# A change to a kernel

A Trainium2 kernel in raw Bass. Each change is traced through the code before it is run; then its result is given, and at the end why.

## The inputs

From the reference program:

~~~python
D_MODEL = 1024
BATCH = 1
SEQ = 256
DEPTH = 2
HEAD_DIM = 64
ATTN_WIDTH = D_MODEL // 2
ATTN_HEADS = ATTN_WIDTH // HEAD_DIM
KV_HEADS = 2
GROUP = ATTN_HEADS // KV_HEADS
IDX_HEADS = 16
IDX_DIM = 64
INDEX_TOPK = 256
Q_BLOCK = 128
CONV_WIDTH = D_MODEL // 4
CONV_KERNEL = 31
POOL_WIDTH = D_MODEL // 4
POOL_GROUPS = 4
POOL_GROUP_DIM = POOL_WIDTH // POOL_GROUPS
POOL_WINDOWS = (2, 4, 8, 16)
POOL_PAD = max(POOL_WINDOWS)
MIX_WIDTH = ATTN_WIDTH + CONV_WIDTH + POOL_WIDTH
D_FF = 4 * D_MODEL
PLE_DIM = 256
ROPE_THETA = 500000.0
ROPE_DIM = HEAD_DIM // 4
MAX_POS_OFFSET = 1024
NORM_EPS = 1e-6
LN_EPS = 1e-5
IN_SIZES = (
    ATTN_WIDTH,
    KV_HEADS * HEAD_DIM,
    KV_HEADS * HEAD_DIM,
    IDX_HEADS * IDX_DIM,
    IDX_DIM,
    IDX_HEADS,
    2 * CONV_WIDTH,
    POOL_WIDTH,
)
IN_WIDTH = int(sum(IN_SIZES))
IN_SPLITS = [int(v) for v in np.cumsum(IN_SIZES)[:-1]]
CHUNK = 64
EPS = 1e-6
LRU_WIDTH = D_MODEL
LRU_BLOCKS = 16
LRU_CONV = 4
LRU_C = 8.0
def setup_inputs(seed=0):
    out = dict(first_inputs(seed))
    for name, value in second_inputs(seed + 1).items():
        if name != "x":
            out[name + "_2"] = value
    return out
def setup_inputs(seed=0):
    import zlib
    import numpy as np
    out = dict(_drawn_inputs(seed))
    spreads = {}
    factors = {'conv_ln_b': 3.102,
     'ffn1_pre_g_2': 5.729,
     'ffn1_post_g_2': 8.0,
     'mix_pre_g_2': 2.745,
     'lru_conv_b_2': 5.661,
     'lru_b_a_2': 64.0,
     'lru_b_x_2': 64.0,
     'mix_post_g_2': 5.007,
     'ffn2_pre_g_2': 7.332,
     'ffn2_post_g_2': 26.484}
    for name, (base, spread) in spreads.items():
        noise = np.random.default_rng([zlib.crc32(name.encode()), seed]).standard_normal(out[name].shape)
        drawn = base * np.exp(spread * noise) if base else spread * noise
        out[name] = __import__('jax').numpy.asarray(drawn.astype(out[name].dtype))
    for name, factor in factors.items():
        out[name] = (out[name] * factor).astype(out[name].dtype)
    return out
~~~

## The kernel

This version passes the check below. Parts that the changes do not touch are left out, as marked.

~~~python
import math
from collections import Counter
import numpy as np
P = 128
S = 256
D = 1024
# ... lines 7 to 14 stand in the diff
FFN2_TILES = FFN2 // P
EPS = 1e-6
# ... lines 17 to 33 left out
OFF = -1.0e30
# ... lines 35 to 42 stand in the diff
        seq += [("down", j), ("up", j + 7)]
# ... lines 44 to 51 stand in the diff
    seq += [("xa", 0), ("v", 4), ("v", 5), ("xa", 1), ("v", 6), ("v", 7), ("xa", 2), ("xa", 3)]
    for j in range(4):
        seq += [("q", j), ("k", j)]
# ... lines 55 to 58 left out
    for gate, prod in (("ga", "lru"), ("gc", "sco")):
        for f in range(2):
            seq += [(gate, 2 * f), (gate, 2 * f + 1), (prod, 2 * f), (prod, 2 * f + 1)]
# ... lines 62 to 68 stand in the diff
class Count:
    def __init__(self, sem):
        self.sem, self.n = sem, 0
class Line:
    def __init__(self, eng, own):
        self.eng, self.own, self.latest = eng, own, None
    def do(self, ins, count=None, by=1):
        count = count or self.own
        ins.then_inc(count.sem, by)
        count.n += by
        self.latest = count
        return count.n
    def settle(self):
        if self.latest is not None:
            self.eng.wait_ge(self.latest.sem, self.latest.n)
class Bank:
    def __init__(self):
        self.free = None
    def take(self, pe, sem, value):
        if self.free is not None:
            pe.wait_ge(*self.free)
        self.free = (sem, value)
def build(nc, a, out):
# ... lines 92 to 94 left out
    f32, f32r, i32 = mybir.dt.float32, mybir.dt.float32r, mybir.dt.int32
# ... lines 96 to 102 stand in the diff
                at = place[0]
                place[0] += -(-int(np.prod(shape[1:])) * 4 // 32) * 32
                assert place[0] <= 229344, (name, place[0])
            assert at + int(np.prod(shape[1:])) * 4 <= 229344, name
            return nc.alloc_sbuf_tensor_at(name, shape, dtype, offset=at)
        UNIT = S * 4
        raw = sb("raw", 0, shape=[P, RAW, CHUNK])
        whi = sb("whi", 0, f32r, shape=[P, RING, CHUNK])
        wlo = sb("wlo", 0, f32r, shape=[P, RING, CHUNK])
        H = sb("H", 0, shape=[P, 2, D])
        xhl = sb("xhl", 0, f32r, shape=[P, KT, 2, S])
        xhi, xlo = xhl[:, :, 0, :], xhl[:, :, 1, :]
        R0 = place[0]
        bhl = sb("bhl", 0, f32r, shape=[P, 2, 32, S])
        bhi, blo = bhl[:, 0, :, :], bhl[:, 1, :, :]
        def unit(n):
            return R0 + n * UNIT
        FH = sb("FH", 0, at=unit(48), shape=[P, 4, 512])
# ... lines 121 to 140 left out
        ident = cst[:, 0:P]
# ... lines 142 to 180 left out
        junk1 = sb("junk1", 0, at=unit(20), shape=[P, 512])
        ang, turns, posf, ysin, ycos = (sb(n, 1, at=unit(56 + k)) for k, n in
# ... lines 183 to 189 stand in the diff
        Rg = sb("Rg", 8, at=unit(8))
        V = sb("V", 0, at=unit(16), shape=[P, 2, 2048])
# ... lines 192 to 198 left out
        XN2 = sb("XN2", 0, at=unit(22), shape=[P, D])
        junk2 = sb("junk2", 0, at=unit(26), shape=[P, 512])
# ... lines 201 to 214 stand in the diff
        def wide(t, u=0, n=8):
# ... lines 216 to 220 left out
        def quad(t):
            return t.rearrange("p (a n) -> p a n", n=P)
        def fcol(fb):
            return slice(fb * 512, (fb + 1) * 512)
        def cols(t):
            return slice(t * P, (t + 1) * P)
        def s1(L, name, j=0):
            return L * B1["end"] + B1[name] + j
        def s2(L, name, j=0):
            return LAYERS * B1["end"] + L * B2["end"] + AT2[name, j]
        def acc_bank(t, fb):
# ... lines 232 to 234 left out
            def nxt(name, by=1):
                seen[name] += by
                eng.wait_ge(sem[name], seen[name])
            nxt.seen = seen
            return nxt
        with nc.Block() as block:
            @block.sync
# ... lines 242 to 253 stand in the diff
                    for n in range(first, end):
                        k = PIECES * L + n
                        if n >= TAP_RING:
                            sp.wait_ge(sem["tap_used"], k - TAP_RING + 1)
                        sp.dma_start(tapw[n % TAP_RING][:, :, :].rearrange("p a n -> p (a n)"),
                                     a["taps"][k * P:(k + 1) * P, :]).then_inc(sem[f"tap_in{n % TAP_RING}"], 16)
                def load_par1(L):
                    sp.dma_start(par1[:, :], a["par1"][L * P:(L + 1) * P, :]).then_inc(sem["par_in"], 16)
                    sp.dma_start(PT[:, :, :].rearrange("p a n -> p (a n)"),
                                 a["p"][L * P:(L + 1) * P, :]).then_inc(sem["p_in"], 16)
                sp.dma_start(H[:, 0, :], a["x"][0:P, :]).then_inc(sem["x_in0"], 16)
                load_gain(1, 0)
                sp.dma_start(cst[:, 0:P], a["consts"][:, 0:P]).then_inc(sem["cst_in"], 16)
                load(0)
                sp.wait_ge(sem["g_in1"], 16)
                sp.dma_start(H[:, 1, :], a["x"][P:2 * P, :]).then_inc(sem["x_in1"], 16)
                sp.wait_ge(sem["w_in0"], 16)
                load(1)
                sp.dma_start(cst[:, K["freqs"]:], a["consts"][:, K["freqs"]:]).then_inc(sem["pos_in"], 16)
                sp.dma_start(pos1[:, :], a["pos1"]).then_inc(sem["pos_in"], 16)
                load(2)
                sp.dma_start(cst[:, P:K["freqs"]], a["consts"][:, P:K["freqs"]]).then_inc(sem["cst2_in"], 16)
                for L in range(LAYERS):
                    for s in range(s1(L, "inp"), s1(L, "end")):
# ... lines 278 to 281 left out
                        if s == 7:
                            load_gain(0, 1)
                            sp.dma_start(posi[:, :], a["pos2"]).then_inc(sem["posi_in"], 16)
                        if s == s1(L, "inp", 9):
                            sp.wait_ge(sem["xn_ready"], 8 * L + 4)
# ... lines 287 to 292 left out
                                sp.wait_ge(sem["split_free"], s1(L - 1, "ple") + 1)
# ... lines 294 to 300 left out
                            sp.wait_ge(sem["xn_ready"], 8 * L + 8)
# ... lines 302 to 314 left out
                            sp.wait_ge(sem["split_free"], s1(LAYERS - 1, "ple") + 1)
                            sp.dma_start(par2[:, 0:P2["end"]], a["par2"][L * P:(L + 1) * P, :]).then_inc(sem["par_in"], 16)
                            sp.wait_ge(sem["xn_ready"], 20 + 12 * L)
# ... lines 318 to 321 left out
                            sp.wait_ge(sem["xn_ready"], 24 + 12 * L)
# ... lines 323 to 330 left out
                                sp.wait_ge(sem["xn_ready"], 28 + 12 * L)
# ... lines 332 to 337 left out
                        sp.dma_start(out[:, t, fcol(fb)], H[:, t, fcol(fb)]).then_inc(sem["out_done"], 16)
                sp.wait_ge(sem["out_done"], 64)
            @block.gpsimd
            def _(pool):
# ... lines 342 to 362 left out
                for L in range(LAYERS):
                    if L:
                        pool.wait_ge(sem["split_free"], s1(L - 1, "ple") + 1)
# ... lines 366 to 369 left out
                    if L == 0:
                        pool.wait_ge(sem["cst2_in"], 16)
# ... lines 372 to 394 left out
                        post(t)
# ... lines 396 to 404 stand in the diff
                    for hd in range(RET_HEADS):
                        nxt("oq", 2)
# ... lines 407 to 417 left out
            def _(act):
                line = Line(act, Count(sem["act_own"]))
# ... lines 420 to 426 stand in the diff
                        n = at[0]
                        s, k = divmod(n, 2)
# ... lines 429 to 436 stand in the diff
                def sq_y(t, bank, last, junk, scale=1.0 / 32):
# ... lines 438 to 473 left out
                act.wait_ge(sem["x_in0"], 16)
# ... lines 475 to 478 left out
                act.wait_ge(sem["x_in1"], 16)
# ... lines 480 to 595 left out
                            act.wait_ge(sem["par_in"], 16 * (L + 1))
# ... lines 597 to 629 left out
                            act.wait_ge(sem["fa"], 2 * L + b + 1)
# ... lines 631 to 683 left out
                for L in range(LAYERS):
                    def ffn(name):
                        s0, m = s2(L, name + "first"), FFN_AT[L, name]
                        for n, (kind, j) in enumerate(ffn2_order()):
                            s = s0 + n
                            if kind == "first":
                                if j == 0:
                                    act.wait_ge(sem["fa"], 2 * m + 1)
                                    do(act.activation(tS[:, 0, :], ub[:, 0, :], ACT.Silu), counts["fg"])
                                    prep(s0 + 4)
                                elif j == 1:
                                    used(s0 + 1)
                                    do(act.activation(tS[:, 1, :], ub[:, 1, :], ACT.Silu), counts["fg"])
                                    prep(s0 + 5)
                                elif j == 3:
                                    first_hi(((0, 0),))
                            elif kind == "up":
                                used(s)
                                do(act.activation(units(tS[:, j % 2, :]), ub[:, 2 * (j % 2):2 * (j % 2) + 2, 0:S],
                                                  ACT.Copy), counts["a_out"])
                                prep(s + 3)
                                nxt("us")
                                do(act.activation(tS[:, j % 2, 0:S], tX[:, j % 2, 0:S], ACT.Silu), counts["act_out"])
                                nxt("hx")
# ... lines 708 to 720 stand in the diff
                                prep(end + 2)
                            sq_y(t, acc_bank, end, junk2, scale)
# ... lines 723 to 770 left out
                    act.wait_ge(sem["par_in"], 16 * (LAYERS + L + 1))
# ... lines 772 to 855 left out
            def _(dve):
                line = Line(dve, Count(sem["dve_own"]))
                do, settle, nxt = line.do, line.settle, waiter(dve)
# ... lines 859 to 865 stand in the diff
                    while at[0] <= 2 * min(upto, TOTAL - 1) + half_:
# ... lines 867 to 875 stand in the diff
                    gains_seen[slot] += 1
                    dve.wait_ge(sem[f"g_in{slot}"], 16 * gains_seen[slot])
# ... lines 878 to 928 left out
                    do(dve.tensor_scalar(yc, pf, -1.0, math.pi / 2, ALU.mult, ALU.add), counts["sin_in"])
# ... lines 930 to 939 left out
                    dve.wait_ge(sem["posi_in"], 16)
# ... lines 941 to 944 left out
                dve.wait_ge(sem["x_in0"], 16)
# ... lines 946 to 949 left out
                dve.wait_ge(sem["x_in1"], 16)
# ... lines 951 to 953 left out
                dve.wait_ge(sem["pos_in"], 32)
                angles_by_token()
                lo(3)
                for L in range(LAYERS):
                    s0 = s1(L, "inp")
                    dve.wait_ge(sem["cst2_in"], 16)
# ... lines 960 to 972 left out
                            dve.wait_ge(sem["sin_ready"], 1)
# ... lines 974 to 987 left out
                    def gated(t):
# ... lines 989 to 993 left out
                    def split(hi_, lo_, src, count):
                        settle()
                        do(dve.tensor_copy(hi_, src))
                        settle()
                        do(dve.tensor_tensor(lo_, src, hi_.bitcast(f32), ALU.subtract), counts[count])
# ... lines 999 to 1019 left out
                    dve.wait_ge(sem["pads_ready"], L + 1)
# ... lines 1021 to 1076 left out
                    dve.wait_ge(sem["par_in"], 16 * (L + 1))
# ... lines 1078 to 1088 left out
                    do(dve.tensor_scalar(cvar[:, :], acc[:, 3, 0:2], LN_EPS, None, ALU.add), counts["var_ready"])
# ... lines 1090 to 1117 left out
                        do(dve.tensor_tensor(x, x, x, ALU.mult), counts["fp"])
# ... lines 1119 to 1147 left out
                                dve.wait_ge(sem["p_in"], 16 * (L + 1))
# ... lines 1149 to 1183 left out
                dve.wait_ge(sem["sin_ready"], 2)
                do(dve.tensor_copy(trig2[:, 2, :], trig2[:, 0, :]))
                for L in range(LAYERS):
                    def softplus():
# ... lines 1188 to 1202 left out
                        do(dve.scalar_tensor_tensor(s_, s_, 1.0, t_, ALU.add, ALU.mult))
                        settle()
# ... lines 1205 to 1210 stand in the diff
                            nxt("fg")
                            if t:
                                used(s0 + 3)
                            else:
                                dve.wait_ge(sem["fa"], 2 * m + 2)
                            do(dve.tensor_tensor(FH[:, t, :], tS[:, t, :], ub[:, 2 + t, :], ALU.mult), counts["fp"])
                        for n, (kind, j) in enumerate(ffn2_order()):
# ... lines 1218 to 1225 left out
                            elif kind == "up":
# ... lines 1227 to 1233 left out
                                nxt("hh")
                                do(dve.tensor_tensor(blo[:, j, :], x, bhi[:, j, :].bitcast(f32), ALU.subtract),
# ... lines 1236 to 1243 stand in the diff
                                    do(dve.tensor_scalar(small[:, 0, :], lam, -1.0, 0.0, ALU.mult, ALU.max))
                                    do(dve.scalar_tensor_tensor(small[:, 1, :], lam, -1.0, lam, ALU.mult, ALU.max),
# ... lines 1246 to 1252 stand in the diff
                                lo(end + 2)
                            post(t, acc_bank)
# ... lines 1255 to 1261 left out
                    def sums(j, slot, dst, count):
# ... lines 1263 to 1266 left out
                    def decayed(hd):
                        nxt("sc2")
                        dve.wait_ge(sem["decay_in"], 16 * (L + 1))
# ... lines 1270 to 1304 left out
                    dve.wait_ge(sem["par_in"], 16 * (LAYERS + L + 1))
                    lo(sv + 5)
                    for n, (kind, j) in enumerate(mix_order()):
# ... lines 1308 to 1314 left out
                        lo(s + 3)
# ... lines 1316 to 1322 stand in the diff
                                for f in (2 * j, 2 * j + 1):
# ... lines 1324 to 1332 left out
                        elif kind in ("q", "k"):
                            dst, slot = (q2, 0) if kind == "q" else (k2, 1)
# ... lines 1335 to 1343 left out
                            if (kind, j) == ("k", 1):
                                dve.wait_ge(sem["sigs"], 8 * (L + 1))
                                settle()
                                do(dve.tensor_tensor(wide(Ig), wide(Ig), wide(Cg), ALU.mult))
                            elif (kind, j) == ("k", 2):
                                dve.wait_ge(sem["exd"], 3 * (L + 1))
# ... lines 1350 to 1420 left out
            def _(pe):
                nxt = waiter(pe)
                due = Counter()
                A_, U_ = [Bank() for _ in range(4)], [Bank() for _ in range(4)]
# ... lines 1425 to 1432 left out
                def arrive(s, k):
                    if arrived[0] < 2 * s + k + 1:
                        arrived[0] = 2 * s + k + 1
                        pe.wait_ge(sem["w_lo"], arrived[0])
                def give(last, event="split_free"):
                    last.then_inc(sem[event], 1)
# ... lines 1439 to 1441 left out
                def wide_tile(o, x_h, x_l, s, c0, first, last, width=512):
                    w_h, w_l = (w[:, s % RING, c0:c0 + width] for w in (whi, wlo))
                    pe.matmul(o, x_h, w_h, start=first, stop=False, skip_group_check=True)
                    pe.matmul(o, x_h, w_l, start=False, stop=False, skip_group_check=True)
                    return pe.matmul(o, x_l, w_h, start=False, stop=last, skip_group_check=True)
# ... lines 1447 to 1466 left out
                def columns(s0, n, fresh, unit_of, banks, t, ready=None, ends=0, free=True):
                    for c in range(n):
                        s = s0 + c
                        order = [(k, fb) for k in range(2) for fb in range(2)]
                        if c == n - 1 and ends:
                            order = [(k, fb) for fb in range(2) for k in range(2)]
# ... lines 1473 to 1484 left out
                def turn(t, bank, source, event):
                    for fb in range(2):
                        nxt(event)
                        fill(A_[bank(t, fb)], "x_ready")
                        for q in range(4):
                            last = pe.transpose(acc[:, bank(t, fb), q * P:(q + 1) * P],
                                                source[:, fb * 512 + q * P:fb * 512 + (q + 1) * P], ident)
                        give(last, "tr_done")
                def tail(s0, unit_of, bank, turned, ready=None, fresh=True, first=None, early=2):
                    def sums(t, fb):
# ... lines 1495 to 1510 left out
                def halves(s0, bank_of, take, turned, done):
                    for t in range(2):
                        for i in range(4):
# ... lines 1514 to 1522 left out
                                give(last)
# ... lines 1524 to 1530 stand in the diff
                        if gated and b == 0:
                            fill(U_[t], "fg")
                        else:
                            fill(U_[2 * b + t], "fp")
                    def turn_first(b, t):
                        pe.wait_ge(sem["fp"], fp0 + (t if gated else 2 * t + b) + 1)
                        A_[2 * b + t].take(pe, sem["hid"], hid0 + (2 * t + 1 if gated else 3 * t + b + 1))
                        for q in range(4):
                            last = pe.transpose(acc[:, 2 * b + t, q * P:(q + 1) * P],
                                                FH[:, 2 * b + t, q * P:(q + 1) * P], ident)
                        give(last, "tr_done")
                    halves(s0, lambda b, t: ub[:, 2 * b + t, :], take, turned0, "fa")
                    for n, (kind, j) in enumerate(order[:tail_at]):
                        s = s0 + n
                        if kind == "first":
                            if j == 3:
                                for b in range(1 if gated else 2):
                                    turn_first(b, 0)
                        elif kind == "up":
                            pair(s, j % 2, event)
# ... lines 1551 to 1556 stand in the diff
                                arrive(s, k)
                                u = 2 * j + k
                                for t in range(2):
                                    for fb in range(2):
                                        if (j, k) == (0, 0):
                                            fill(A_[acc_bank(t, fb)], "y_free")
                                        last = wide_tile(acc[:, acc_bank(t, fb), :], bhi[:, u, cols(t)], blo[:, u, cols(t)],
                                                         s, k * D + fb * 512, (j, k) == (0, 0), False)
                            give(last)
                    j0 = order[tail_at][1]
                    tail(s0 + tail_at, lambda i: 2 * j0 + i, acc_bank, turned1,
                         ready=lambda i: pe.wait_ge(sem["hid"], hid0 + hid_of(j0 + i // 2, event)), fresh=False)
# ... lines 1569 to 1575 stand in the diff
                        u = u0 + k0 + k
                        ins = wide_tile(bank, xh[:, u, cols(t)], xl[:, u, cols(t)], s, k * 512,
                                        first and k == 0, last and k == 3, width)
                    return ins
                pe.wait_ge(sem["cst_in"], 16)
                turn(0, acc_bank, XN1, "xn_ready")
                hid0 = 0
                for L in range(LAYERS):
# ... lines 1584 to 1634 left out
                    def pool_in(f):
# ... lines 1636 to 1733 left out
                                pe.wait_ge(sem["yc_ready"], 2 * L + g // 2 + 1)
# ... lines 1735 to 1760 left out
                    pe.wait_ge(sem["par_in"], 16 * (L + 1))
# ... lines 1762 to 1793 left out
                    def made(i):
# ... lines 1795 to 1804 left out
                    for t in range(2):
                        due["pd"] += 1
                        for fb in range(2):
                            U_[2 * t + fb].take(pe, sem["pd"], due["pd"])
# ... lines 1809 to 1827 left out
                                give(last, "half_done")
# ... lines 1829 to 1837 stand in the diff
                        due["sigs"] += 2
                        for place_ in A_[0:2]:
                            place_.take(pe, sem["sigs"], due["sigs"])
# ... lines 1841 to 1896 left out
                    for n, (kind, j) in enumerate(mix_order()):
# ... lines 1898 to 1906 left out
                        elif kind in ("q", "k"):
                            slot = 0 if kind == "q" else 1
# ... lines 1909 to 1942 left out
                        elif kind == "lru":
                            pe.wait_ge(sem["hid"], hid_y)
                            block_of(s, j, 1, "md", bhi, blo, 16)
                        elif kind == "sco":
                            pe.wait_ge(sem["hid"], hid_s)
# ... lines 1948 to 1954 left out
                            pe.wait_ge(sem["mx"], 4 * L + 4)
# ... lines 1956 to 1964 stand in the diff
    t = np.arange(P)
# ... lines 1966 to 1975 left out
        f, lo = n // 2, 64 * (n % 2)
# ... lines 1977 to 1998 left out
def block_chunks(m):
    k, n = m.shape
    return m.reshape(k // 512, 4, P, n // 512, 512).transpose(3, 0, 2, 1, 4).reshape(-1, P, CHUNK)
def twice(v):
    v = v.reshape(GROUPS, 64, -1).transpose(1, 0, 2).reshape(64, -1)
    return np.concatenate([v, v], axis=0)
# ... lines 2005 to 2015 left out
def both_gates(w_a, w_x):
    out = np.zeros((P, 8, 2, 64), np.float32)
    for f in range(8):
        out[0:64, f, 0], out[0:64, f, 1] = w_a[2 * f], w_x[2 * f]
# ... lines 2020 to 2026 stand in the diff
    for l in range(LAYERS):
        wl = v["w_in"][l]
# ... lines 2029 to 2046 left out
    for l in range(LAYERS):
        parts = {}
        for n in ("1", "2"):
            wl = v[f"ffn{n}_w_in_2"][l]
# ... lines 2051 to 2056 stand in the diff
        ga, gb, gc = np.split(gates, 3, axis=1)
        thirds = np.stack([z.reshape(D, 4, 256) for z in (sc, sh, sb)], axis=2).reshape(D, 3072)
# ... lines 2059 to 2088 left out
def kernel(**inputs):
    import concourse.bacc as bacc
# ... lines 2091 to 2097 stand in the diff
    build(nc, drams, out)
    r = run_bass_kernel_spmd(nc, [{f"in_{n}": z for n, z in arrays.items()}], core_ids=[0])
    return unpack(np.asarray(r.results[0]["out_h"]))
~~~

## The check

Each version is built for the chip and then run in the instruction-level simulator with its race detector on. The run must end, and the outputs must be finite and agree with the reference within bounds. A version can fail by a data race, a semaphore race, a deadlock, NaN or inf, wrong values, a read of memory that it has not written, or a refusal by the build. The simulator fills memory that was never written with NaN and refuses most reads of bytes that still belong to an earlier tile.

## Change 1, to the kernel above

~~~diff
--- before.py
+++ after.py
@@ -7,8 +7,9 @@
 KT = D // P
 LAYERS = 2
 RING = 4
-RAW = 2
+RAW = 4
 CHUNK = 2048
+SCRATCH = 1024
 HALF = CHUNK // 2
 FFN1 = 4096
 FFN2 = 2816
@@ -35,8 +36,16 @@
 UP1, DOWN1 = FFN1 // 256, FFN1 // 256
 N1 = dict(inp=11, out=4, ffn=UP1 + DOWN1, ple=1, gate=4)
 B1 = dict(inp=0, out=11, ffn=15, ple=47, gate=48, end=52)
-B2 = dict(f1=0, v=33, end=142, f2=109)
 OUT_ORDER = (0, 1, 6, 7, 2, 3, 4, 5)
+PRODUCTS = ("b11", "t1", "t3", "t2", "b22", "b21", "t4")
+QUARTERS = ("b11", "b12", "b22", "b21")
+QUARTER_AT = dict(b11=0, b21=1, b12=2, b22=3)
+LIES_IN = dict(b11="b11", t1="b11", t3="b12", t2="b11", b22="b22", b21="b21", t4="b11")
+DONE_WITH = dict(b11="t4", b12="t3", b22="b22", b21="b21")
+SUMS_AFTER = dict(b11=(("t1", "b12", "b11"), ("t3", "b22", "b12")), t1=(("t2", "b22", "b11"),), t2=(("t4", "b21", "b11"),))
+SUM_ORDER = ("t1", "t3", "t2", "t4")
+X_SUMS = dict(t1=0, t2=1, t3=2, b22=3)
+X_SUM_ORDER = (0, 1, 3, 2)
 def ffn1_order():
     seq = [("first", j) for j in range(4)] + [("up", 4), ("up", 5), ("up", 6)]
     for j in range(9):
@@ -44,8 +53,9 @@
     return seq + [("down", j) for j in range(9, 16)]
 def ffn2_order():
     seq = [("first", j) for j in range(4)] + [("up", j) for j in range(4, 10)]
+    seq += [("prod", n) for n in range(len(PRODUCTS))] + [("up", 14), ("up", 15)]
     for j in range(6):
-        seq += [("down", j), ("up", 10 + 2 * j), ("up", 11 + 2 * j)]
+        seq += [("down", j), ("up", 16 + j)]
     return seq + [("down", j) for j in range(6, 11)]
 def mix_order():
     seq = [("v", j) for j in range(4)]
@@ -62,7 +72,46 @@
     return seq + [("mix", j) for j in range(4)]
 ORDER2 = [("f1" + n, j) for n, j in ffn2_order()] + mix_order() + [("f2" + n, j) for n, j in ffn2_order()]
 AT2 = {key: n for n, key in enumerate(ORDER2)}
+B2 = dict(end=len(ORDER2))
 FFN_AT = {(0, "f1"): 2, (0, "f2"): 3, (1, "f1"): 4, (1, "f2"): 5}
+FFN2_OPS = len(ffn2_order())
+def places():
+    free, came = [-1] * RAW, [0] * RAW
+    lies, loads, chunk, made = [], [], 0, 0
+    quarter = {}
+    def load(until):
+        nonlocal chunk
+        slot = min(range(RAW), key=lambda n: free[n])
+        loads.append((chunk, slot, free[slot]))
+        chunk += 1
+        came[slot] += 1
+        free[slot] = until
+        return slot, came[slot]
+    for s, key in enumerate([("", 0)] * (LAYERS * B1["end"]) + ORDER2 * LAYERS):
+        if not key[0].endswith("prod"):
+            lies.append((*load(s), None))
+            continue
+        n, name = key[1], PRODUCTS[key[1]]
+        if n < len(QUARTERS):
+            q = QUARTERS[n]
+            quarter[q] = load(s - n + PRODUCTS.index(DONE_WITH[q]))
+        else:
+            loads.append(None)
+        slot, count = quarter[LIES_IN[name]]
+        if name[0] == "b":
+            lies.append((slot, count, None))
+        else:
+            lies.append((slot, 0, made + SUM_ORDER.index(name)))
+        if n == len(PRODUCTS) - 1:
+            made += len(SUM_ORDER)
+    return lies, loads
+LIES, LOADS = places()
+def quarters_of(s0):
+    got = {q: LOADS[s0 + n][1] for n, q in enumerate(QUARTERS)}
+    nth = {q: sum(1 for x in LOADS[:s0 + n + 1] if x and x[1] == got[q]) for n, q in enumerate(QUARTERS)}
+    return got, nth
+UNITS_AT = [s for s, key in enumerate([("", 0)] * (LAYERS * B1["end"]) + ORDER2 * LAYERS)
+            if key[0].endswith("prod") and key[1] == 0]
 P1 = dict(conv_b=0, ln_g=4, ln_b=8, pool_scale=12, conv_pw=14, pool_w=1038, end=1294)
 P2 = dict(conv_w=0, conv_b=32, b_a=40, b_x=48, lam=56, sc_w=64, w_ax=88, end=1112, place=1624)
 K = dict(ident=0, tri=128, rcount=256, freqs=768, freq=776, end=778)
@@ -96,7 +145,7 @@
     ACT, ALU, AX = mybir.ActivationFunctionType, mybir.AluOpType, mybir.AxisListType
     TOTAL = LAYERS * (B1["end"] + B2["end"])
     with ExitStack() as ctx:
-        place = [16640]
+        place = [SCRATCH + 256]
         def sb(name, units, dtype=f32, at=None, shape=None):
             shape = shape or [P, units, S]
             if at is None:
@@ -183,7 +232,11 @@
                                         enumerate(("ang", "turns", "posf", "ysin", "ycos")))
         place[0] = free_at
         par2 = sb("par2", 0, shape=[P, P2["place"]])
+        XA_AT = place[0]
         XA = sb("XA", 0, shape=[P, 8, 3 + S])
+        UB = sb("UB", 0, at=XA_AT, shape=[P, 4, 512])
+        sxh = sb("sxh", 0, f32r, at=unit(24), shape=[P, 16, P])
+        sxl = sb("sxl", 0, f32r, at=unit(56), shape=[P, 16, P])
         DEC = sb("DEC", 0, at=free_at + P2["w_ax"] * 4, shape=[P, RET_HEADS * RSPAN])
         SM = cst[:, K["rcount"]:K["rcount"] + RSPAN]
         Ag = sb("Ag", 8, at=unit(0))
@@ -201,14 +254,14 @@
         acc = ctx.enter_context(nc.psum_tensor("acc", [P, 4, 512], f32))
         ub = ctx.enter_context(nc.psum_tensor("ub", [P, 4, 512], f32))
         rb = acc[:, 3, S:S + PAIRS]
-        names = ("x_in0 x_in1 cst_in cst2_in pos_in posi_in par_in p_in decay_in g_in0 g_in1 w_in0 w_in1 w_in2 w_in3 out_done w_hi w_lo split_free "
+        names = ("x_in0 x_in1 cst_in cst2_in pos_in posi_in par_in p_in decay_in g_in0 g_in1 w_in0 w_in1 w_in2 w_in3 w_in4 w_in5 w_in6 w_in7 out_done w_hi w_lo split_free "
                  "act_own dve_own pool_own ssy ssh ry rh y_free h_ready xn_ready tr_done xh x_ready half_done pd us "
                  "a_out hx hh hid sg_ready act_out in_free qk_ready cd_ready xz za zr zt ze scaled ah dots_done relu_ready relu_used "
                  "scores_done masked_out sm_ready exp_ready pt_done pt_ready pv_done tap_in0 tap_in1 tap_in2 tap_in3 tap_used "
                  "spare_ready cz yt_done yc_ready c_ready mean_done ha_ready sq_ready stat_done var_ready rstd_ready spread_ready rb_ready sig_ready "
                  "pool_in pool_out pads_ready aux_ready prod_ready sin_in sin_ready p_ready gates_done root_in "
                  "root_ready coef_ready has xs sd md sigs exd va oq ro sm2 pv2 rp rph rx sc2 mh mx mixed par_free "
-                 "va_done fa fg fp fr").split()
+                 "va_done fa fg fp fr summed s_sum s_hi s_ready st_act st_dve st_g st_fh").split()
         sem = {n: ctx.enter_context(nc.semaphore(n)) for n in names}
         def two(t, u):
             return t[:, u:u + 2, :].rearrange("p a n -> p (a n)")
@@ -242,12 +295,15 @@
             def _(sp):
                 done = Counter()
                 def load(s, parts=(0, 1)):
+                    if LOADS[s] is None:
+                        return
+                    chunk, slot, until = LOADS[s]
                     for k in parts:
-                        n, c = 2 * s + k, slice(k * HALF, (k + 1) * HALF)
-                        if s >= RAW:
-                            sp.wait_ge(sem["w_lo"], n - 2 * RAW + 1)
-                        sp.dma_start(raw[:, s % RAW, c], a["w"][s * P:(s + 1) * P, c]).then_inc(
-                            sem[f"w_in{n % (2 * RAW)}"], 16)
+                        c = slice(k * HALF, (k + 1) * HALF)
+                        if until >= 0:
+                            sp.wait_ge(sem["w_lo"], 2 * until + k + 1)
+                        sp.dma_start(raw[:, slot, c], a["w"][chunk * P:(chunk + 1) * P, c]).then_inc(
+                            sem[f"w_in{2 * slot + k}"], 16)
                 def load_gain(slot, row):
                     sp.dma_start(gain[:, slot, :], a["gains"][row * P:(row + 1) * P, :]).then_inc(sem[f"g_in{slot}"], 16)
                 def load_taps(L, first, end):
@@ -396,9 +452,8 @@
                     for t in range(2):
                         pre(t)
                 for L in range(LAYERS):
-                    if L == 0:
-                        pool.wait_ge(sem["split_free"], s1(LAYERS - 1, "ple") + 1)
-                        do(pool.memset(XA[:, :, 0:3], 0.0), counts["pads_ready"])
+                    pool.wait_ge(sem["st_fh"], 4 * L + 2)
+                    do(pool.memset(XA[:, :, 0:3], 0.0), counts["pads_ready"])
                     for t in range(2):
                         post(t, 4 * EPS)
                         pre(t)
@@ -420,7 +475,7 @@
                 do, settle, nxt = line.do, line.settle, waiter(act)
                 counts = {n: Count(sem[n]) for n in (
                     "fr fg w_hi ssy ssh xh a_out hh sg_ready act_out relu_ready exp_ready pt_ready c_ready za ze ah "
-                    "yc_ready pool_in sq_ready sig_ready sin_ready root_ready oq rph mh va sigs exd").split()}
+                    "yc_ready pool_in sq_ready sig_ready sin_ready root_ready oq rph mh va sigs exd s_hi st_act st_g").split()}
                 at = [0]
                 def prep(upto, half_=1):
                     while at[0] <= 2 * min(upto, TOTAL - 1) + half_:
@@ -429,8 +484,12 @@
                         if s >= RING and k == 0:
                             act.wait_ge(sem["split_free"], s - RING + 1)
                         c = slice(k * HALF, (k + 1) * HALF)
-                        act.wait_ge(sem[f"w_in{n % (2 * RAW)}"], 16 * (n // (2 * RAW) + 1))
-                        do(act.activation(whi[:, s % RING, c], raw[:, s % RAW, c], ACT.Copy), counts["w_hi"])
+                        slot, came, made = LIES[s]
+                        if made is None:
+                            act.wait_ge(sem[f"w_in{2 * slot + k}"], 16 * came)
+                        else:
+                            act.wait_ge(sem["summed"], 2 * made + k + 1)
+                        do(act.activation(whi[:, s % RING, c], raw[:, slot, c], ACT.Copy), counts["w_hi"])
                         at[0] += 1
                 def used(s):
                     act.wait_ge(sem["split_free"], s + 1)
@@ -708,13 +767,34 @@
                                 do(act.activation(bhi[:, j, :], tX[:, j % 2, 0:S], ACT.Copy), counts["hh"])
                                 if j == 4:
                                     first_hi(((0, 1),))
+                                elif 5 <= j <= 8:
+                                    i = X_SUM_ORDER[j - 5]
+                                    nxt("s_sum")
+                                    do(act.activation(sxh[:, 4 * i:4 * i + 4, :], quad(UB[:, i, :]), ACT.Copy), counts["s_hi"])
+                                elif j == 14:
+                                    for t in range(2):
+                                        nxt("tr_done")
+                                        do(act.activation(bhi[:, 10:14, cols(t)], quad(acc[:, t, :]), ACT.Copy), counts["hh"])
+                            elif kind == "prod":
+                                prep(s + 3)
+                                if j == 0:
+                                    used(s)
+                                    act.wait_ge(sem["s_ready"], 4 * (m - 2) + 4)
+                                    do(act.activation(UB[:, 0, :], acc[:, 0, :], ACT.Copy), counts["st_act"])
+                                elif j == 3:
+                                    used(s)
+                                    do(act.activation(UB[:, 1, :], acc[:, 0, :], ACT.Copy), counts["st_act"])
+                                elif j >= 5:
+                                    act.wait_ge(sem["st_dve"], 5 * (m - 2) + j - 3)
+                                    x = UB[:, 8 - j, :]
+                                    do(act.activation(x, x, ACT.Silu), counts["st_g"])
                             else:
-                                prep(min(s + 3, s0 + 32))
+                                prep(min(s + 3, s0 + FFN2_OPS - 1))
                                 if (name, j) == ("f1", 4):
                                     nxt("root_in")
                                     do(act.activation(small[:, 2, :], small[:, 1, :], ACT.Exp, scale=-1.0),
                                        counts["root_ready"])
-                        return s0 + 32
+                        return s0 + FFN2_OPS - 1
                     def norms(end, scale, more=True):
                         for t in range(2):
                             if t:
@@ -859,7 +939,7 @@
                 counts = {n: Count(sem[n]) for n in (
                     "fp w_lo y_free h_ready xn_ready x_ready hx hid us pd xs sd md rp rx mx mixed sm2 root_in coef_ready "
                     "par_free p_ready in_free zr masked_out scaled qk_ready relu_used sm_ready prod_ready ha_ready "
-                    "var_ready spread_ready sin_in c_ready has").split()}
+                    "var_ready spread_ready sin_in c_ready has summed s_sum s_ready st_dve st_fh").split()}
                 at = [0]
                 gains_seen = [0, 0]
                 def lo(upto, half_=1):
@@ -867,9 +947,21 @@
                         s, k = divmod(at[0], 2)
                         c = slice(k * HALF, (k + 1) * HALF)
                         dve.wait_ge(sem["w_hi"], at[0] + 1)
-                        do(dve.tensor_tensor(wlo[:, s % RING, c], raw[:, s % RAW, c], whi[:, s % RING, c].bitcast(f32),
+                        do(dve.tensor_tensor(wlo[:, s % RING, c], raw[:, LIES[s][0], c], whi[:, s % RING, c].bitcast(f32),
                                              ALU.subtract), counts["w_lo"])
                         at[0] += 1
+                        s0 = max((u for u in UNITS_AT if u <= s), default=-len(PRODUCTS))
+                        if k and s - s0 < len(PRODUCTS):
+                            weight_sums(s0, PRODUCTS[s - s0])
+                def weight_sums(s0, behind):
+                    slot, nth = quarters_of(s0)
+                    for _, plus, minus in SUMS_AFTER.get(behind, ()):
+                        settle()
+                        for k in range(2):
+                            c = slice(k * HALF, (k + 1) * HALF)
+                            dve.wait_ge(sem[f"w_in{2 * slot[plus] + k}"], 16 * nth[plus])
+                            do(dve.tensor_tensor(raw[:, slot[minus], c], raw[:, slot[plus], c], raw[:, slot[minus], c],
+                                                 ALU.subtract), counts["summed"])
                 def used(s):
                     dve.wait_ge(sem["split_free"], s + 1)
                 def gain_in(slot):
@@ -1205,6 +1297,26 @@
                         do(dve.scalar_tensor_tensor(s_, s_, 2.0, relu_, ALU.mult, ALU.add))
                         settle()
                         do(dve.tensor_scalar(coef, s_, -8.0, None, ALU.mult), counts["coef_ready"])
+                    def input_sum(n):
+                        h, l = xhi.bitcast(f32), xlo.bitcast(f32)
+                        (h11, h12, h21, h22), (l11, l12, l21, l22) = (
+                            [x[:, k:k + 4, cols(t)] for t in range(2) for k in (0, 4)] for x in (h, l))
+                        sums, e, g = [quad(UB[:, i, :]) for i in range(4)], quad(FH[:, 2, :]), quad(FH[:, 3, :])
+                        settle()
+                        if n in (0, 3):
+                            p, q, op = ((h21, l21), (h22, l22), ALU.add) if n == 0 else ((h11, l11), (h21, l21), ALU.subtract)
+                            do(dve.tensor_tensor(e, p[0], q[0], op))
+                            do(dve.tensor_tensor(g, p[1], q[1], op))
+                            settle()
+                            do(dve.tensor_tensor(sums[0 if n == 0 else 2], e, g, ALU.add), counts["s_sum"])
+                        elif n == 1:
+                            do(dve.tensor_tensor(sums[1], sums[0], h11, ALU.subtract))
+                            settle()
+                            do(dve.tensor_tensor(sums[1], sums[1], l11, ALU.subtract), counts["s_sum"])
+                        else:
+                            do(dve.tensor_tensor(sums[3], h12, sums[1], ALU.subtract))
+                            settle()
+                            do(dve.tensor_tensor(sums[3], sums[3], l12, ALU.add), counts["s_sum"])
                     def ffn(name):
                         s0, m = s2(L, name + "first"), FFN_AT[L, name]
                         def first(t):
@@ -1236,8 +1348,43 @@
                                    counts["hid"])
                                 if j == 4:
                                     first_lo(((0, 1),))
+                                if 4 <= j <= 7:
+                                    input_sum(j - 4)
+                                if 6 <= j <= 9:
+                                    i = X_SUM_ORDER[j - 6]
+                                    nxt("s_hi")
+                                    do(dve.tensor_tensor(sxl[:, 4 * i:4 * i + 4, :], quad(UB[:, i, :]),
+                                                         sxh[:, 4 * i:4 * i + 4, :].bitcast(f32), ALU.subtract), counts["s_ready"])
+                                elif j == 14:
+                                    for t in range(2):
+                                        nxt("hh")
+                                        do(dve.tensor_tensor(blo[:, 10:14, cols(t)], quad(acc[:, t, :]),
+                                                             bhi[:, 10:14, cols(t)].bitcast(f32), ALU.subtract), counts["hid"])
+                            elif kind == "prod":
+                                u = m - 2
+                                if j == 4:
+                                    dve.wait_ge(sem["st_act"], 2 * u + 2)
+                                    do(dve.tensor_tensor(UB[:, 2, :], UB[:, 1, :], acc[:, 1, :], ALU.add), counts["st_dve"])
+                                    settle()
+                                    do(dve.tensor_tensor(UB[:, 3, :], UB[:, 2, :], acc[:, 2, :], ALU.add), counts["st_dve"])
+                                elif j == 5:
+                                    used(s - 1)
+                                    settle()
+                                    do(dve.tensor_tensor(UB[:, 2, :], UB[:, 2, :], acc[:, 3, :], ALU.add), counts["st_dve"])
+                                elif j == 6:
+                                    used(s - 1)
+                                    do(dve.tensor_tensor(FH[:, 0, :], UB[:, 0, :], acc[:, 0, :], ALU.add), counts["st_dve"])
+                                lo(s + 3)
+                                if j == 6:
+                                    dve.wait_ge(sem["st_g"], 2 * u + 2)
+                                    settle()
+                                    do(dve.tensor_tensor(FH[:, 0, :], FH[:, 0, :], UB[:, 2, :], ALU.mult), counts["st_fh"])
+                                    used(s)
+                                    do(dve.tensor_tensor(FH[:, 1, :], UB[:, 1, :], acc[:, 2, :], ALU.add), counts["st_dve"])
+                                    settle()
+                                    do(dve.tensor_tensor(FH[:, 1, :], FH[:, 1, :], UB[:, 3, :], ALU.mult), counts["st_fh"])
                             else:
-                                lo(min(s + 3, s0 + 32))
+                                lo(min(s + 3, s0 + FFN2_OPS - 1))
                                 if (name, j) == ("f1", 3):
                                     dve.wait_ge(sem["par_in"], 16 * (LAYERS + L + 1))
                                     lam = par2[:, P2["lam"]:P2["lam"] + 8]
@@ -1246,7 +1393,7 @@
                                        counts["root_in"])
                                 elif (name, j) == ("f1", 5):
                                     softplus()
-                        return s0 + 32
+                        return s0 + FFN2_OPS - 1
                     def norms(end, more=True):
                         for t in range(2):
                             if t:
@@ -1316,7 +1463,7 @@
                         if kind == "xa":
                             slot = (0, 0, 0, 1)[j]
                             if j == 0:
-                                dve.wait_ge(sem["pads_ready"], LAYERS + 1)
+                                dve.wait_ge(sem["pads_ready"], LAYERS + 1 + L)
                             sums(j, slot, XA[:, 2 * j:2 * j + 2, 3:], "xs")
                             for k in range(4):
                                 settle()
@@ -1524,7 +1671,31 @@
                             elif part:
                                 give(last, done)
                     xs_seen[0] += 4
-                def ffn(s0, order, event, tail_at, hid0, turned0, turned1):
+                def product(u, s, name):
+                    if name == "t1":
+                        pe.wait_ge(sem["s_ready"], 4 * u + 4)
+                    n = dict(b11=0, t1=1, t3=2, t2=0, b22=3, b21=0, t4=2)[name]
+                    event, value = dict(b11=("st_act", 2 * u + 1), t1=("st_dve", 5 * u + 1), t3=("st_dve", 5 * u + 2),
+                                        t2=("st_act", 2 * u + 2), b22=("st_dve", 5 * u + 3), b21=("st_dve", 5 * u + 4),
+                                        t4=("st_dve", 5 * u + 5))[name]
+                    A_[n].take(pe, sem[event], value)
+                    for k in range(4):
+                        arrive(s, k // 2)
+                        if name in X_SUMS:
+                            x_h, x_l = (x[:, 4 * X_SUMS[name] + k, :] for x in (sxh, sxl))
+                        else:
+                            half_, t = dict(b11=(0, 0), b21=(4, 0), t4=(4, 1))[name]
+                            x_h, x_l = (x[:, half_ + k, cols(t)] for x in (xhi, xlo))
+                        last = wide_tile(acc[:, n, :], x_h, x_l, s, k * 512, name not in ("t2", "t4") and k == 0, k == 3)
+                    give(last)
+                def turn_unit(u, hid):
+                    for t in range(2):
+                        pe.wait_ge(sem["st_fh"], 2 * u + t + 1)
+                        A_[t].take(pe, sem["hid"], hid + t)
+                        for q in range(4):
+                            last = pe.transpose(acc[:, t, q * P:(q + 1) * P], FH[:, t, q * P:(q + 1) * P], ident)
+                        give(last, "tr_done")
+                def ffn(s0, order, event, tail_at, hid0, turned0, turned1, unit_no=None):
                     gated = event == "us"
                     fp0 = due["fp"]
                     def take(b, t):
@@ -1551,6 +1722,10 @@
                             if j == 4:
                                 for b in range(1 if gated else 2):
                                     turn_first(b, 1)
+                            elif gated and j == 14:
+                                turn_unit(unit_no, hid0 + 10)
+                        elif kind == "prod":
+                            product(unit_no, s, PRODUCTS[j])
                         else:
                             pe.wait_ge(sem["hid"], hid0 + hid_of(j, event))
                             for k in range(2):
@@ -1569,7 +1744,7 @@
                 def hid_of(j, event):
                     if event == "pd":
                         return max(j + 1, 5)
-                    return max(2 * j, 3)
+                    return max(3, *(u - 1 if u < 10 else 11 if u < 14 else 9 if u == 14 else u - 3 for u in (2 * j, 2 * j + 1)))
                 def wide_block(s, k0, t, bank, first, last, xh, xl, u0=0, width=512):
                     for k in range(4):
                         arrive(s, k // 2)
@@ -1829,9 +2004,9 @@
                     xs_seen[0] += 4
                 for L in range(LAYERS):
                     XN_in = XN1 if L == 0 else XN2
-                    ffn(s2(L, "f1first"), ffn2_order(), "us", 29, hid0, lambda: turn(1, acc_bank, XN_in, "xn_ready"),
-                        lambda: turn(0, acc_bank, XN2, "xn_ready"))
-                    hid0 += 20
+                    ffn(s2(L, "f1first"), ffn2_order(), "us", FFN2_OPS - 4, hid0, lambda: turn(1, acc_bank, XN_in, "xn_ready"),
+                        lambda: turn(0, acc_bank, XN2, "xn_ready"), 2 * L)
+                    hid0 += 18
                     sv = s2(L, "v", 0)
                     def lru_gates(p):
                         pe.wait_ge(sem["has"], 4 * L + p + 1)
@@ -1956,9 +2131,9 @@
                     tail(s2(L, "mix", 0), lambda i: 8 + i, acc_bank, lambda: turn(0, acc_bank, XN2, "xn_ready"),
                          ready=mixed, first=lambda: turn_m(1), early=1)
                     last_one = L + 1 == LAYERS
-                    ffn(s2(L, "f2first"), ffn2_order(), "us", 29, hid0, lambda: turn(1, acc_bank, XN2, "xn_ready"),
-                        (lambda: None) if last_one else (lambda: turn(0, acc_bank, XN2, "xn_ready")))
-                    hid0 += 20
+                    ffn(s2(L, "f2first"), ffn2_order(), "us", FFN2_OPS - 4, hid0, lambda: turn(1, acc_bank, XN2, "xn_ready"),
+                        (lambda: None) if last_one else (lambda: turn(0, acc_bank, XN2, "xn_ready")), 2 * L + 1)
+                    hid0 += 18
 def constants():
     c = np.zeros((P, K["end"]), np.float32)
     c[:, 0:P] = np.eye(P)
@@ -2020,7 +2195,8 @@
         out[64:P, f, 0], out[64:P, f, 1] = w_x[2 * f + 1], w_a[2 * f + 1]
     return out.reshape(P, 8 * P)
 def in_order(parts, order):
-    return [parts[name][j][None] for name, j in order]
+    return [parts[name][QUARTER_AT[QUARTERS[j]] if name.endswith("prod") else j][None] for name, j in order
+            if not name.endswith("prod") or j < len(QUARTERS)]
 def lay_out(v):
     w, par1, par2, ps, gains, taps = [], [], [], [], [], []
     heads = [half * 4 + f for f in range(4) for half in range(2)]
@@ -2051,6 +2227,7 @@
             both = np.stack([wl[:, 0:FFN2].reshape(D, FFN2_TILES, P), wl[:, FFN2:].reshape(D, FFN2_TILES, P)], axis=2)
             parts[f"f{n}up"] = chunks(tiles(both.reshape(D, 2 * FFN2)))
             parts[f"f{n}first"] = block_chunks(np.concatenate([wl[:, 0:512], wl[:, FFN2:FFN2 + 512]], axis=1))
+            parts[f"f{n}prod"] = block_chunks(np.concatenate([wl[:, FFN2 + 1280:FFN2 + 1792], wl[:, 1280:1792]], axis=1))
             parts[f"f{n}down"] = column_chunks(v[f"ffn{n}_w_out_2"][l])
         m = v["w_mix_in_2"][l]
         xa, ya, q, k, vv, g, sb, sc, sh, gates = np.split(m, [1024, 2048, 3072, 4096, 6144, 8192, 9216, 10240, 11264], axis=1)
@@ -2091,7 +2268,7 @@
     from concourse import mybir
     from concourse.bass_utils import run_bass_kernel_spmd
     arrays = lay_out({k: np.asarray(v) for k, v in inputs.items()})
-    nc = bacc.Bacc("TRN2", target_bir_lowering=False, num_devices=1)
+    nc = bacc.Bacc("TRN2", target_bir_lowering=False, num_devices=1, dynamic_dma_scratch_size=SCRATCH)
     drams = {n: nc.dram_tensor(f"in_{n}", z.shape, mybir.dt.from_np(z.dtype), kind="ExternalInput").ap()
              for n, z in arrays.items()}
     out = nc.dram_tensor("out_h", (P, 2, D), mybir.dt.float32, kind="ExternalOutput").ap()
~~~

### Trace

1. Hunks in order.
- Constants: `RAW` 2→4, `SCRATCH`, product tables.
- `ffn2_order`: seven "prod" steps replace up tiles 10..13.
- `places()`: slot, arrival and sum indices per step.
- SBUF: start 1280, `UB` over `XA`, `sxh` at unit 24, `sxl` at unit 56.
- Semaphores: `w_in4..7` and eight new names.
- SP `load`: table-driven slot and `w_lo` wait.
- Pool: pads memset in every layer behind `st_fh`.
- ACT: `prep` through `LIES`, copies and Silu for the unit.
- DVE: `weight_sums`, `input_sum`, combinations.
- PE: `product`, `turn_unit`, `hid_of`, tail index, `hid0 += 18`.
- Host: packing, scratch size.

2. Order and lengths. Old list: 4+6+18+5=33. New: 4+6+7+2+12+5=36, so `FFN2_OPS - 1` is 35 and the tail starts at 32, again four downs (j=7..10). Chunks: `in_order` drops prods 4..6, and `places()` appends `None` there. The host rows and `chunk` agree.

3. Does the algebra hold? With A split by token and K half, `input_sum` gives S1=A21+A22, S2=S1−A11, S4=A12−S2, S3=A11−A21 in slots 0,1,3,2. `SUMS_AFTER` gives T1=b12−b11, T3=b22−b12, T2=b22−T1, then b21−T2. Bank 0 holds P1, then P1+S2·T2 (`t2` starts without `start`). UB2=U2+S1·T1, UB3=UB2+S3·T3, UB2+=S4·b22, FH0=P1+A12·b21, FH1=U2+S3·T3+A22·(b21−T2). These are the four Winograd results. Columns 512..1023 are the gate half (`wl[:, 1280:1792]`); Silu goes to UB3 and UB2, so FH0 uses UB2 and FH1 uses UB3. `QUARTER_AT` matches `block_chunks` (column block outer, K inner). Correct.

4. Accumulation bits. `t2` continues bank 0 and `t4` bank 2, with `start` false. The Trainium skill's PSUM page says TensorE adds where the bit is set and that engine reads leave it. b11 and t3 set those bits; the intervening t1 and b22 use banks 1 and 3, which clear only their own banks. b21 restarts bank 0 after `st_act` 2u+2. Sound.

5. Raw slots around a unit, s0 = its first step. Four slots free at s0−4..s0−1 receive b11, b12, b22, b21, so b22 waits for the `w_lo` of up 8. `weight_sums` behind b11 needs b12 and b22; `lo` walks steps in order, so up 8's `lo` is already finished. The sum behind t2 needs b21, which waits only up 9's `lo`. No cycle. Then up 14 takes b12's slot after t3's `w_lo`; up 15 b22's after s0+4; down 0 b21's after s0+5; the next b11's after t4. Could a DMA overwrite a quarter still being summed? Last readers are t3, b22's own split, b21's own split and t4, all before those `w_lo` values.

6. Sum writes. T1 overwrites b11 only after `lo(b11)`, which waited `w_hi`, and each sum begins with `settle()`. T3 overwrites b12 after T1 settles. ACT waits `2*made+k+1`; increments come as t1,t3,t2,t4, two each, matching `SUM_ORDER`. Each `w_in` semaphore serves one slot half, and reuse is behind a consumer's `w_lo`.

7. Stall test by hand. DVE reaches `lo(s0)` at up 7, so T1 and T3 exist when ACT preps t1 (up 8) and t3 (up 9). DVE's up 9 `lo` reaches t3, passing t1, so T2 exists for ACT's prod 0 `prep` of t2. DVE prod 0 splits t2 and makes the last sum; ACT preps t4 at prod 3, before its `used`. DVE prod 3 needs that `w_hi`, available. At prod 6 ACT preps down 0 after b21's `split_free`; b21 needs `st_act` 2u+2 and `w_lo` of s0+5, both earlier. ACT then needs `st_dve` 5u+3 from DVE prod 5, which waits only b22. DVE prod 6 `lo` and then `st_g` 2u+2 follow. It runs through.

8. Bank values. `st_dve`: UB2=5u+1, UB3=5u+2, UB2 again=5u+3, FH0=5u+4, FH1=5u+5. PE frees t1, t3, b22, b21, t4 on exactly these. DVE at j=4 reads banks 1 and 2 after `st_act` 2u+2, which implies t2 and the earlier matmuls finished; the tensor-engine page has matmuls complete in program order. `t4` waits 5u+2 before touching bank 2. No collision.

9. UB traffic. Input sums are read by ACT (`s_sum`) and DVE; ACT's first overwrite waits `s_ready` 4u+4, the last of those reads. ACT's Silu of UB3 waits 5u+2 and of UB2 waits 5u+3; DVE multiplies after `st_g` 2u+2. Pads: memset waits `st_fh` 4L+2 = the second product of unit 2L, after every UB access; DVE's xa waits `LAYERS+1+L`. Nothing later in that layer writes UB before XA is read.

10. Aliases. `sxh` covers bhi units 24..31, over XN2 (22..25) and junk2 (26..27). XN2's last transpose precedes x being split, hence precedes up 5. junk2 is written at the tail. FH 48..55 is blo 16..23: blo 16 is first written at up 16, after the unit transposes were consumed in up 14. FH[2:4] scratch ends before blo 20. Whether `tS`, `tX` or another ffn buffer sits in units 28..31 or 56..63 is in left-out lines.

11. Is `hid` consistent? Up 4 gives 2, the second turned tile 3, up 9 gives 8, up 14 gives 9, unit halves 10 and 11, up 15 gives 12, up 21 gives 18. `hid_of` and `hid0 + 10 + t` agree; 18 in total agrees. ACT's two `tr_done`/`hh` at up 14 pair with DVE's two `hh` waits.

12. Space and names. Raw grows 16384 bytes, scratch returns 15360: net 1024 plus nothing for aliased tensors. UB's 8192 bytes fit in XA's 8288. The total depends on unseen buffers. Twelve more semaphores leave roughly 145, under the 256 on the core, of which some are reserved. Operands: f32r outputs from ACT and DVE; GpSimd touches only SBUF.

13. SP now runs two loads further ahead, so the `s == 7` posi DMA goes earlier. If load(7) precedes it, it follows `w_lo` of step 3, whose `lo(3)` comes after `angles_by_token()`. The exact placement is left out.

14. Weighing: no printed line gives a fault. The riskiest new access is the in-place sum over raw quarters, closed by `w_hi`, `settle()` and the `2*until+k+1` wait. Residual risk is unseen aliases of units 28..31 and 56..63, and the SBUF total. The forecast is a pass.

Verdict before the run: it passes the check (chance of passing: 77 in 100).

### Result

The version passed the check. It also gave the right result on a Trainium2 chip.

## Why change 1 passed

A near version failed with a data race:

~~~text
RaceCondition: Single-core race (core 0)
READ(raw_49) without proper synchronization with prior op WRITE(raw_49) which is DVE instruction #744, but this READ is only synchronized with DVE instructions through #741.
Prior Instruction I-7222 : DVE TensorTensor wait:S[w_in0]>=464 out=[dt.float32@raw_49_set+4096:[[8192, 128], [1, 1024]]] in=[dt.float32@raw_49_set:[[8192, 128], [1, 1024]], dt.float32@raw_49_set+4096:[[8192, 128], [1, 1024]]] op=AluOpType.subtract  update:S[summed]++1
[cut]
~~~

From that version to this one (the hunks that bear on the fault; 4 others are left out):

~~~diff
--- before.py
+++ after.py
@@ -54,5 +54,5 @@
 def ffn2_order():
     seq = [("first", j) for j in range(4)] + [("up", j) for j in range(4, 10)]
-    seq += [("st", n) for n in range(len(PRODUCTS))] + [("up", 14), ("up", 15)]
+    seq += [("prod", n) for n in range(len(PRODUCTS))] + [("up", 14), ("up", 15)]
     for j in range(6):
         seq += [("down", j), ("up", 16 + j)]
@@ -89,5 +89,5 @@
         return slot, came[slot]
     for s, key in enumerate([("", 0)] * (LAYERS * B1["end"]) + ORDER2 * LAYERS):
-        if not key[0].endswith("st"):
+        if not key[0].endswith("prod"):
             lies.append((*load(s), None))
             continue
@@ -112,5 +112,5 @@
     return got, nth
 UNITS_AT = [s for s, key in enumerate([("", 0)] * (LAYERS * B1["end"]) + ORDER2 * LAYERS)
-            if key[0].endswith("st") and key[1] == 0]
+            if key[0].endswith("prod") and key[1] == 0]
 P1 = dict(conv_b=0, ln_g=4, ln_b=8, pool_scale=12, conv_pw=14, pool_w=1038, end=1294)
 P2 = dict(conv_w=0, conv_b=32, b_a=40, b_x=48, lam=56, sc_w=64, w_ax=88, end=1112, place=1624)
@@ -2196,6 +2196,6 @@
     return out.reshape(P, 8 * P)
 def in_order(parts, order):
-    return [parts[name][QUARTER_AT[QUARTERS[j]] if name.endswith("st") else j][None] for name, j in order
-            if not name.endswith("st") or j < len(QUARTERS)]
+    return [parts[name][QUARTER_AT[QUARTERS[j]] if name.endswith("prod") else j][None] for name, j in order
+            if not name.endswith("prod") or j < len(QUARTERS)]
 def lay_out(v):
     w, par1, par2, ps, gains, taps = [], [], [], [], [], []
~~~

The easiest break is the name test that decides which steps are products. `ORDER2` also holds `f1first` and `f2first`. `key[0].endswith("prod")` excludes them; the near version's `endswith("st")` includes them, because "first" ends in "st".

There, `places()` read the four first steps as b11, t1, t3 and t2, and `UNITS_AT` also listed their start. `weight_sums` then made four extra sums, eight increments of `summed`. `made` grows only when `n == len(PRODUCTS) - 1`, so the true unit kept the same sum indices. Its waits `2 * made + k + 1` were already met by the wrong sums.

The message fits. Replaying `places()` with "st", the 29th arrival in slot 0 (464/16) is the first true unit's b21, and b11 lies in slot 2, at offset 4096. The write is therefore the t4 sum, `raw[minus]` from `raw[plus]`. The reader is not named; likely it is ACT's copy of t4 into `whi`, which waited for a count the sums at the first steps had already reached. In the passing version each increment of `summed` belongs to one printed product unit, so that wait is real. `in_order` under "st" also permutes the first chunks. The rule, that a reader must be synchronized with its own write, comes from the message and the code.

The trace in hindsight. The forecast was right. Steps 6 and 7 carried it: they check the sum counts and their arrival before ACT's waits. No step tested the name match on which those counts rest; step 2 accepted it without checking `f1first` and `f2first`.

Step 12 is false: "roughly 145" semaphores; the printed list has 128, still under the 256 on the core, of which some are reserved.

Step 7 rests partly on left-out lines (DVE's `lo` call in "up"), as does step 10 for units 28 to 31 and 56 to 63 and step 13 for where the loads stand. The result settles the doubts about those aliases and the SBUF total for this build and run, on simulator and chip.

To carry over. When a change selects steps by a name suffix, test the suffix against every existing key, since one accidental match shifts slot tables and semaphore counts computed from it.
